# A change to a kernel

A Trainium2 kernel in Tile. Each change is traced through the code before it is run; then its result is given, and at the end why.

## The inputs

From the reference program:

~~~python
D_MODEL = 1024
BATCH = 1
SEQ = 1024
DEPTH = 1
ATT_HEADS = 8
ATT_KV_HEADS = 2
ATT_HEAD_DIM = 64
ATT_GROUP = ATT_HEADS // ATT_KV_HEADS
WINDOW = 128
ATT_BLOCK = 128
RET_HEADS = 4
RET_KEY_DIM = 128
RET_VAL_DIM = 256
RET_CHUNK = 128
D_FF = -(-8 * D_MODEL // (3 * 256)) * 256
EPS = 1e-6
ATT_Q_W = ATT_HEADS * ATT_HEAD_DIM
ATT_KV_W = ATT_KV_HEADS * ATT_HEAD_DIM
RET_QK_W = RET_HEADS * RET_KEY_DIM
RET_V_W = RET_HEADS * RET_VAL_DIM
IN_WIDTHS = (ATT_Q_W, ATT_KV_W, ATT_KV_W, RET_QK_W, RET_QK_W, RET_V_W, RET_V_W, D_MODEL, D_MODEL)
D_IN = sum(IN_WIDTHS)
kernel_name = "hybrid_swa_sink_alibi_retention_gated_swiglu"
_drawn_inputs = setup_inputs
def setup_inputs(seed: int = 0) -> dict:
    key = jax.random.key(seed)
    ks = jax.random.split(key, 16)
    f32 = jnp.float32
    def w(k, shape, fan_in):
        return jax.random.normal(k, shape, f32) * (fan_in ** -0.5)
    return {
        "x": jax.random.normal(ks[0], (BATCH, SEQ, D_MODEL), f32),
        "norm_mix": 1.0 + 0.02 * jax.random.normal(ks[1], (DEPTH, D_MODEL), f32),
        "w_in": w(ks[2], (DEPTH, D_MODEL, D_IN), D_MODEL),
        "att_sinks": 0.5 * jax.random.normal(ks[3], (DEPTH, ATT_HEADS), f32),
        "ret_gn_gain": 1.0 + 0.02 * jax.random.normal(ks[4], (DEPTH, RET_V_W), f32),
        "w_att_o": w(ks[5], (DEPTH, ATT_Q_W, D_MODEL), ATT_Q_W),
        "w_ret_o": w(ks[6], (DEPTH, RET_V_W, D_MODEL), RET_V_W),
        "w_out": w(ks[7], (DEPTH, D_MODEL, D_MODEL), D_MODEL),
        "norm_ffn": 1.0 + 0.02 * jax.random.normal(ks[8], (DEPTH, D_MODEL), f32),
        "w_gate": w(ks[9], (DEPTH, D_MODEL, D_FF), D_MODEL),
        "w_up": w(ks[10], (DEPTH, D_MODEL, D_FF), D_MODEL),
        "w_down": w(ks[11], (DEPTH, D_FF, D_MODEL), D_FF),
        "final_norm": 1.0 + 0.02 * jax.random.normal(ks[12], (D_MODEL,), f32),
    }
def setup_inputs(seed=0):
    import zlib
    import numpy as np
    out = dict(_drawn_inputs(seed))
    spreads = {}
    factors = {'norm_mix': 3.416,
     'att_sinks': 35.392,
     'ret_gn_gain': 8.0,
     'norm_ffn': 12.333,
     'final_norm': 8.352}
    for name, (base, spread) in spreads.items():
        noise = np.random.default_rng([zlib.crc32(name.encode()), seed]).standard_normal(out[name].shape)
        drawn = base * np.exp(spread * noise) if base else spread * noise
        out[name] = __import__('jax').numpy.asarray(drawn.astype(out[name].dtype))
    for name, factor in factors.items():
        out[name] = (out[name] * factor).astype(out[name].dtype)
    return out
~~~

## The kernel

This version passes the check below. Parts that the changes do not touch are left out, as marked.

~~~python
from contextlib import ExitStack
import numpy as np
import concourse.bass as bass
import concourse.tile as tile
from concourse import mybir
from concourse.masks import make_identity
from concourse._compat import with_exitstack
F32 = mybir.dt.float32
F32R = mybir.dt.float32r
AF = mybir.ActivationFunctionType
ALU = mybir.AluOpType
P = 128
S = 1024
D = 1024
FF = 2816
KD = D // P
NH = 2
HT = S // NH
NB = S // P
NF = FF // P
EPS = 1e-6
@with_exitstack
def trunk(ctx, tc, xT, gmix, gffn, ggn, gfin, sinks, w_in, w_rv, w_att_o, w_ret_o, w_out,
          w_gate, w_up, w_down, c_bias, c_bias0, c_mask, c_mT, c_dt, c_dq, c_dk, outT):
# ... lines 25 to 27 left out
    const = ctx.enter_context(tc.tile_pool(name="const", bufs=1))
    sm = ctx.enter_context(tc.tile_pool(name="sm", bufs=3))
    up = ctx.enter_context(tc.tile_pool(name="up", bufs=NSLOT))
    wst = ExitStack()
    wp = wst.enter_context(tc.tile_pool(name="wp", bufs=4))
    dr = ctx.enter_context(tc.tile_pool(name="dr", bufs=1, space=bass.MemoryType.DRAM))
    pj = ctx.enter_context(tc.tile_pool(name="pj", bufs=4, space=bass.MemoryType.PSUM))
    pa = ctx.enter_context(tc.tile_pool(name="pa", bufs=4, space=bass.MemoryType.PSUM))
    def ut(name, dt=F32):
        return up.tile([P, HT], dt, tag="u", name=name)
    def bank(name):
        return pj.tile([P, 512], F32, tag="pj", name=name)
    def abank(name):
        return pa.tile([P, 512], F32, tag="pa", name=name)
    def cload(src, name, pool=None, dt=F32):
        t = (pool or const).tile(list(src.shape), dt, name=name)
        nc.gpsimd.dma_start(t, src)
        return t
    gmix_s = const.tile([P, KD], F32, name="gmix_s")
    nc.scalar.dma_start(gmix_s, gmix)
    ident = const.tile([P, P], F32, name="ident")
    make_identity(nc, ident)
    ones = const.tile([P, 1], F32, name="ones")
    nc.gpsimd.memset(ones, 1.0)
    mhalf = const.tile([P, 4], F32, name="mhalf")
    nc.gpsimd.memset(mhalf, -0.5)
    d_m1 = dr.tile([KD, NH, P, HT], F32, name="d_m1")
# ... lines 55 to 61 stand in the diff
        nc.scalar.copy(out=hi, in_=raw)
        low(lo, raw, hi, eng)
    def wpart(w, a, b=1024, eng=None):
        hi, lo, raw, src = w
        c = slice(a, min(b, src.shape[1]))
        nc.sync.dma_start(raw[:, c], src[:, c])
        split(raw[:, c], hi[:, c], lo[:, c], eng)
    def wload(src, name, defer=False):
        if len(src.shape) == 3:
            src = src.rearrange("p k c -> p (k c)")
        n = src.shape[1]
        raw = wp.tile([P, 1024], F32, tag="raw", name=name + "_r", bufs=2)
        hi = wp.tile([P, 1024], F32R, tag="whi", name=name + "_h")
        lo = wp.tile([P, 1024], F32R, tag="wlo", name=name + "_l")
        w = hi, lo, raw, src
        if not defer:
            wpart(w, 0)
        return w
    def mm3(ps, wh, wl, xh, xl, start, stop):
        nc.tensor.matmul(ps, lhsT=wh, rhs=xh, start=start, stop=False)
        nc.tensor.matmul(ps, lhsT=wh, rhs=xl, start=False, stop=False)
        nc.tensor.matmul(ps, lhsT=wl, rhs=xh, start=False, stop=stop)
    def proj_half(w, X, half, nk, name):
        wh, wl = w[:2]
        ps = bank(name)
        for k in range(nk):
            c = slice(k * P, (k + 1) * P)
            xh, xl = X[k][half]
            mm3(ps, wh[:, c], wl[:, c], xh, xl, k == 0, k == nk - 1)
        return ps
    def gained(src, g, name):
        hi = ut(name + "_h", F32R)
        lo = ut(name + "_l", F32R)
        nc.scalar.activation(hi, src, AF.Copy, scale=g)
        nc.vector.scalar_tensor_tensor(out=lo, in0=src, scalar=g, in1=hi.bitcast(F32), op0=ALU.mult, op1=ALU.subtract)
        return hi, lo
    def square_acc(acc, src, first, name):
        if first:
            nc.scalar.activation(acc, src, AF.Square)
        else:
# ... lines 102 to 114 stand in the diff
        nc.gpsimd.tensor_tensor(out=r, in0=r, in1=mhalf[:, :nb], op=ALU.pow)
        return r
    def rstd_bcast(r, n, name, bank=bank):
        nb = n // P
        psb = bank(name + "_b")
        for t in range(nb):
            nc.tensor.matmul(psb[:, t * P:(t + 1) * P], lhsT=r[:, t:t + 1].broadcast_to([P, P]), rhs=ident,
                             start=True, stop=True)
        return psb[:, :n]
    xv = xT.rearrange("(k p) (h c) -> k h p c", p=P, h=NH)
    ov = outT.rearrange("(k p) c -> k p c", p=P)
    wz = const.tile([P, 256], mybir.dt.bfloat16, name="wz")
    nc.vector.memset(wz, 0.0)
    pw = abank("warm")
    for a in range(18):
        nc.tensor.matmul(pw[:, :256], lhsT=wz[:, :P], rhs=wz, start=True, stop=True)
    hT = [[None, None] for _ in range(KD)]
    bc1 = [wp.tile([P, HT], F32, name=f"bc1{a}", bufs=1) for a in range(NH)]
    rn = const.tile([P, NB], F32, name="rn")
    wk = wload(w_in[U_AK], "wak", defer=True)
    wv = wload(w_in[U_AV], "wav", defer=True)
    wpart(wk, 0, 256)
    xs = [[None, None] for _ in range(KD)]
    lastx = [None]
    def xload(k, half):
        t = ut(f"x{k}{half}")
        lastx[0] = nc.sync.dma_start(t, xv[k, half])
        xs[k][half] = t
        hT[k][half] = gained(t, gmix_s[:, k:k + 1], f"z{k}{half}")
    def kv_step(ps, w, k, half):
        c = slice(k * P, (k + 1) * P)
        xh, xl = hT[k][half]
        mm3(ps, w[0][:, c], w[1][:, c], xh, xl, k == 0, k == KD - 1)
    W = {}
    pk_, pv_, accs = [], [], []
    region = ExitStack()
    region.enter_context(tc.manual_schedule(engines={mybir.EngineType.SP}))
    for half in range(NH):
        pk_.append(bank(f"ak_p{half}"))
        pv_.append(abank(f"av_p{half}"))
        for k in range(KD):
# ... lines 156 to 166 left out
            else:
                kv_step(pv_[half], wv, k, half)
                if k == 5:
                    rr = [rstd_sum([accs[0]], HT, "rs10", rn[:, 0:4], abank)]
# ... lines 171 to 173 left out
        if half == 1:
            after = ExitStack()
            after.enter_context(tc.issue_after(getattr(lastx[0], "ins", lastx[0])))
            W["q", 0] = wload(w_in[U_AQ], "waq0")
            region.close()
        acc = ut(f"ssq{half}")
# ... lines 180 to 184 left out
    gfin_s = cload(gfin, "gfin_s")
    sink_s = cload(sinks, "sink_s")
    dk_s = cload(c_dk, "dk_s")
    def times_rstd(out, ps, half, scale=None):
# ... lines 189 to 193 left out
    def store(dst, t):
        nc.scalar.dma_start(dst, t)
# ... lines 196 to 203 left out
    with tc.tile_pool(name="kp", bufs=1) as kp:
# ... lines 205 to 262 left out
        def s1(i, half, n2):
# ... lines 264 to 268 left out
            for m in range(2):
# ... lines 270 to 272 left out
                lo = P if n == 0 else 0
# ... lines 274 to 293 left out
            js = slice(4 * n2, 4 * n2 + 4)
# ... lines 295 to 313 left out
        def s2(i, half, n2):
            pt = abank(f"pt{i}{half}{n2}")
            for c in range(4):
                cs = slice(c * P, (c + 1) * P)
                nc.tensor.transpose(pt[:, cs], U[i, half][2][n2][:, cs], ident)
            pair = []
            for d in range(2):
# ... lines 321 to 324 left out
                hi = ut(f"pmh{i}{half}{n2}{d}", F32R)
                lo = ut(f"pml{i}{half}{n2}{d}", F32R)
# ... lines 327 to 329 left out
        def s3(i, half, n2):
            if n2 == 0:
                att[i][half] = ut(f"ath{i}{half}", F32R), ut(f"atl{i}{half}", F32R)
            ah, al = att[i][half]
            po = abank(f"po{i}{half}{n2}")
            for m in range(2):
# ... lines 336 to 338 left out
                for d in ds_:
                    b = n - d
                    bs = slice((b % 4) * P, (b % 4 + 1) * P)
# ... lines 342 to 345 left out
            cs = slice(n2 * 256, (n2 + 1) * 256)
# ... lines 347 to 396 left out
        for half in range(NH):
# ... lines 398 to 405 left out
    RT = {}
# ... lines 407 to 411 left out
        ps = proj_half(W["r" + which, h], hT, half, KD, f"r{which}_p{h}{half}")
# ... lines 413 to 415 left out
    def rv_chunk(h, c2):
        if c2 == 0:
            W["rv", h] = [wload(w_rv[h, s], f"wrv{h}{s}") for s in range(2)]
        ps = bank(f"rv_p{h}{c2}")
        vh = ut(f"rvh{h}{c2}", F32R)
        vl = ut(f"rvl{h}{c2}", F32R)
        for cc in range(2):
            t = 2 * c2 + cc
            oc = slice(cc * 256, (cc + 1) * 256)
            tt = slice((t % 4) * P, (t % 4 + 1) * P)
            for kk in range(KD):
                wh, wl = W["rv", h][kk // 4][:2]
                c = slice((kk % 4) * 256, (kk % 4 + 1) * 256)
                xh, xl = hT[kk][t // 4]
# ... lines 430 to 439 left out
    def r1(h, half):
        qT, kT = RT["q", h, half], RT["k", h, half]
        pk = abank(f"pk{h}{half}")
        ps = abank(f"rs{h}{half}")
        for c in range(4):
            cs = slice(c * P, (c + 1) * P)
            nc.tensor.transpose(pk[:, cs], kT[:, cs], ident)
        for c in range(4):
            cs = slice(c * P, (c + 1) * P)
# ... lines 449 to 452 left out
        hl = ut(f"sTh{h}{half}", F32R), ut(f"sTl{h}{half}", F32R)
# ... lines 454 to 457 left out
        hl = ut(f"qdh{h}{half}", F32R), ut(f"qdl{h}{half}", F32R)
        split(qd, *hl)
        RT["qd", h, half] = hl
    def vch(h, c):
        vh, vl = RT["v", h, c // 2]
        cs = slice((c % 2) * 256, (c % 2 + 1) * 256)
        return vh[:, cs], vl[:, cs]
    def r2a(h, half):
        kh, kl = RT["kn", h, half]
        for c2 in range(2):
            pst = abank(f"rst{h}{half}{c2}")
            cs_ = [c for c in (4 * half + 2 * c2, 4 * half + 2 * c2 + 1) if c < NB - 1]
            for c in cs_:
                cs = slice((c % 4) * P, (c % 4 + 1) * P)
# ... lines 472 to 484 left out
    def r2b(h, half):
        sh, sl = RT["s", h, half]
        qh, ql = RT["qd", h, half]
        ys = []
        for c2 in range(2):
# ... lines 490 to 492 left out
            for cc in range(2):
                c = 4 * half + 2 * c2 + cc
                cs = slice((c % 4) * P, (c % 4 + 1) * P)
# ... lines 496 to 514 left out
    def r3(h, half):
        ys = RT["y", h, half]
# ... lines 517 to 525 left out
    def rg_chunk(b, half):
        if half == 0:
            W["rg", b] = wload(w_in[U_RG + b], f"wrg{b}")
        ps = proj_half(W["rg", b], hT, half, KD, f"rg_p{b}{half}")
        on = ut(f"onr{b}{half}")
# ... lines 531 to 534 left out
        nc.vector.tensor_tensor(out=s, in0=s, in1=on, op=ALU.mult)
        hl = ut(f"reh{b}{half}", F32R), ut(f"rel{b}{half}", F32R)
        split(s, *hl)
        ret[b][half] = hl
    def proj_chunks(h):
        c = [lambda w=w, hf=hf: rqk_chunk(h, hf, w) for w in ("q", "k") for hf in range(NH)]
# ... lines 541 to 543 left out
    rest = [lambda b=b, hf=hf: rg_chunk(b, hf) for b in range(KD) for hf in range(NH)]
    for h in range(4):
# ... lines 546 to 549 left out
        for half in range(NH):
            r1(h, half)
            fl.pop(0)()
            r2a(h, half)
            fl.pop(0)()
            r2b(h, half)
            fl.pop(0)()
            if h == 3:
                fl.pop(0)()
            r3(h, half)
            if h < 3:
                fl.pop(0)()
    for f in rest[8:]:
        f()
    mT = [[None, None] for _ in range(KD)]
    for b in range(KD):
        w = wload(w_ret_o[b], f"wro{b}")
        for half in range(NH):
# ... lines 568 to 573 left out
            nc.vector.tensor_tensor(out=sg, in0=ps, in1=sg, op=ALU.mult)
            nc.vector.tensor_tensor(out=m1, in0=m1, in1=sg, op=ALU.add)
            hl = ut(f"mh{b}{half}", F32R), ut(f"ml{b}{half}", F32R)
            split(m1, *hl)
            mT[b][half] = hl
    gf_ = gffn_s
    hn = [[None, None] for _ in range(KD)]
    bc2 = [ut(f"bc2{half}") for half in range(NH)]
    accs2 = []
    x2t = [[None, None] for _ in range(KD)]
    WO = {}
    def wo_x(b, half):
        t = ut(f"x2{b}{half}")
        nc.sync.dma_start(t, xv[b, half])
        x2t[b][half] = t
    def wo_w(b, half):
        r = fraw(w_out[b].rearrange("p k c -> p (k c)"), f"wout{b}{half}_r")
        WO[b, half] = [fsplit(r[:, c:c + 512], f"wout{b}{half}{c}") for c in (0, 512)]
    def wo_mm(b, half):
        ps = bank(f"wo_p{b}{half}")
        for k in range(KD):
            wh, wl = WO[b, half][k // 4]
# ... lines 596 to 601 stand in the diff
        nc.vector.tensor_tensor(out=t, in0=WO.pop((b, half)), in1=t, op=ALU.add)
        store(d_x2[b, half], t)
        if b == 0:
            accs2.append([ut(f"ssq2{half}")])
        if b < KD - 2:
            square_acc(accs2[half][0], t, b == 0, f"sq2{b}{half}")
        else:
            accs2[half].append(ut(f"sq2{b}{half}"))
            nc.scalar.activation(accs2[half][-1], t, AF.Square)
    def normed(b, half):
        t = x2t[b][half]
        nc.vector.scalar_tensor_tensor(out=t, in0=t, scalar=gf_[:, b:b + 1], in1=bc2[half],
                                       op0=ALU.mult, op1=ALU.mult)
        hn[b][half] = t
    def bc2_store(half, r):
        nc.scalar.copy(out=bc2[half], in_=rstd_bcast(r, HT, f"rs2{half}"))
    NJ = KD // 2
    X7 = {q: [None] * NJ for q in ("b11", "b21", "b22", "t1", "t2", "t3", "t4")}
    def xhi(q, j, t):
        hl = ut(f"X{q}{j}h", F32R), ut(f"X{q}{j}l", F32R)
        nc.scalar.copy(out=hl[0], in_=t)
        X7[q][j] = hl
    def xlo(q, j, t):
        low(X7[q][j][1], t, X7[q][j][0])
    wst.close()
    fst = ExitStack()
    fr = fst.enter_context(tc.tile_pool(name="fr", bufs=1, reuse_waits="tile"))
    fw = fst.enter_context(tc.tile_pool(name="fw", bufs=1, reuse_waits="tile"))
    def fraw(src, name):
        t = fr.tile([P, 1024], F32, tag="fraw", name=name, bufs=4)
        nc.sync.dma_start(t, src)
        return t
    def fsplit(src, name):
        hi = fw.tile([P, 512], F32R, tag="fwh", name=name + "_h", bufs=10)
        lo = fw.tile([P, 512], F32R, tag="fwl", name=name + "_l", bufs=10)
        split(src, hi, lo)
        return hi, lo
    def fsum(a, b, name):
        t = fr.tile([P, 512], F32, tag="fsum", name=name, bufs=4)
        nc.vector.tensor_tensor(out=t, in0=a, in1=b, op=ALU.add)
        return t
    E = mybir.EngineType
    manual = ExitStack()
    manual.enter_context(tc.manual_schedule(engines={E.DVE, E.Activation, E.Pool, E.SP}))
    steps, at = [], {}
    def ahead(k, f):
        at.setdefault(max(k, 0), []).append(f)
    for half in range(NH):
        for b in range(KD):
            k = len(steps)
            ahead(k - 3, lambda b=b, half=half: wo_x(b, half))
# ... lines 653 to 671 stand in the diff
        def raw(self, key):
            c = slice(0, 1024) if key[:2] == "ra" else slice(1024, 2048)
            self.s[key] = fraw(self.src[:, c], f"{self.name}_{key}")
        def cut(self, key, src):
            self.s[key] = fsplit(src, f"{self.name}_{key}")
        def add(self, key, a, b):
            self.s[key] = fsum(a, b, f"{self.name}_{key}")
        def done(self, r, c, t):
            if self.gate:
                s = ut(f"fs{self.p}{r}{c}") if (r, c) == (0, 0) else t
                nc.scalar.activation(s, t, AF.Silu)
                SIL[self.p, r, c] = s
# ... lines 684 to 690 stand in the diff
            b = {2: 1, 3: 5}.get(k, k)
            if get:
# ... lines 693 to 699 stand in the diff
            if k == 1:
                s["p1"] = ut(n + "_p1")
                nc.scalar.copy(out=s["p1"], in_=s["b", 1])
            elif k == 2:
                self.done(0, 0, s["b", 1])
            elif k == 6:
                s["n"] = ut(n + "_n")
                tt(out=s["n"], in0=s["b", 6], in1=s["p1"], op=ALU.subtract)
            elif k == 7:
                s["m"] = ut(n + "_m")
                tt(out=s["m"], in0=s["n"], in1=s["b", 7], op=ALU.add)
            else:
                r, c = {5: (1, 1), 4: (1, 0), 3: (0, 1)}[k]
                t = ut(f"{n}_c{k}")
                if k == 5:
                    tt(out=t, in0=s["m"], in1=s["b", 5], op=ALU.subtract)
                elif k == 4:
                    tt(out=t, in0=s["m"], in1=s["b", 4], op=ALU.add)
                else:
                    tt(out=t, in0=s["b", 5], in1=s["n"], op=ALU.subtract)
                self.done(r, c, t)
        def prep(self, k, rb):
            s = self.s
            if k == 1:
                self.cut("a11", s[rb][:, A11])
            elif k == 2:
                self.cut("a12", s[rb][:, A12])
            elif k == 6:
                self.cut("w2", s["s2"])
            elif k == 7:
                self.cut("w3", s["s3"])
            elif k == 5:
                self.cut("w1", s["s1"])
            elif k == 4:
# ... lines 734 to 736 left out
        def sums(self, k, rb):
            s = self.s
            if k == 1:
                self.add("s1", s["ra"][:, A21], s["ra"][:, A22])
            elif k == 2:
                self.add("s2", s["s1"], s[rb][:, A11])
            elif k == 3:
                self.add("s3", s["ra"][:, A21], s[rb][:, A11])
            else:
                self.add("s4", s["s2"], s[rb][:, A12])
    units = [Unit(w[p], f"f{k}{p}", p, k == "g") for p in range(NF // 2) for w, k in ((w_gate, "g"), (w_up, "u"))]
    NFILL, LEAD = 8, 6
    fsteps = []
    for i in range(NFILL):
        fsteps.append((units[i], 1))
        if i > 0:
            fsteps.append((units[i - 1], 2))
    fsteps.append((units[NFILL - 1], 2))
    for i, u in enumerate(units):
        fsteps += [(u, k) for k in ((6, 7, 5, 4, 3) if i < NFILL else (1, 6, 2, 7, 5, 4, 3))]
    for k, (u, q) in enumerate(fsteps, NWO):
        steps.append((lambda u=u, q=q: u.mm(q), lambda u=u, q=q: u.evac(q)))
        full = u not in units[:NFILL]
        rb = "rb" if full else "rc"
        if q == 1:
            ahead(k - LEAD - 3, lambda u=u: u.raw("rb"))
            if full:
                ahead(k - LEAD - 2, lambda u=u: u.raw("ra"))
                for d, i in ((1, 1), (0, 2), (-1, 3), (-3, 4)):
                    ahead(k - LEAD - d, lambda u=u, i=i: u.sums(i, "rb"))
        if q == 6 and not full:
            ahead(k - LEAD - 4, lambda u=u: u.raw("ra"))
            ahead(k - LEAD - 3, lambda u=u: u.raw("rc"))
            for d, i in ((2, 1), (1, 2), (0, 3), (-2, 4)):
                ahead(k - LEAD - d, lambda u=u, i=i: u.sums(i, "rc"))
        ahead(k - LEAD, lambda u=u, q=q, rb=rb: u.prep(q, "rb" if q in (1, 2) else rb))
    class Items:
        def __init__(self):
            self.l, self.due, self.i = [], [], 0
        def add(self, f):
            self.l.append(f)
        def split(self, q, j, t, d=2):
            n = len(self.l)
            self.due += [(n + d - 1, lambda: xhi(q, j, t())), (n + d + 1, lambda: xlo(q, j, t()))]
        def take(self, n):
            for _ in range(n):
                for f in [f for i, f in self.due if i <= self.i]:
                    f()
                self.due = [(i, f) for i, f in self.due if i > self.i]
                if self.l:
                    self.l.pop(0)()
# ... lines 788 to 792 left out
    for b in range(KD):
        late0.add(lambda b=b: normed(b, 0))
        late0.split("b21" if b % 2 else "b11", b // 2, lambda b=b: hn[b][0])
    T = [[[None] for _ in range(5)] for _ in range(NJ)]
    for j in range(NJ):
        e0, o0, e1, o1 = [lambda j=j, d=d, h=h: hn[2 * j + d][h] for h in range(NH) for d in range(2)]
        t1, t2, t3, t4 = [lambda j=j, i=i: T[j][i][0] for i in range(1, 5)]
        late1.add(lambda j=j: normed(2 * j, 1))
        late1.add(lambda j=j: normed(2 * j + 1, 1))
        late1.add(lambda j=j, a=e0, b=e1: tt2(T[j][1], None, a, b, ALU.subtract))
        late1.add(lambda j=j, a=o1, b=t1: tt2(T[j][2], f"t2_{j}", a, b, ALU.add))
        late1.split("t2", j, t2)
    for j in range(NJ):
        e0, o0, e1, o1 = [lambda j=j, d=d, h=h: hn[2 * j + d][h] for h in range(NH) for d in range(2)]
        t1, t2, t3, t4 = [lambda j=j, i=i: T[j][i][0] for i in range(1, 5)]
        late1.add(lambda j=j, a=e1, b=o1: tt2(T[j][3], None, a, b, ALU.subtract))
        late1.split("t3", j, t3)
        late1.split("t1", j, t1, 3)
    for j in range(NJ):
        e0, o0, e1, o1 = [lambda j=j, d=d, h=h: hn[2 * j + d][h] for h in range(NH) for d in range(2)]
        t1, t2, t3, t4 = [lambda j=j, i=i: T[j][i][0] for i in range(1, 5)]
# ... lines 814 to 960 stand in the diff
    dist = np.where(j <= i, i - j, i + P - j)
    bias = np.zeros((4, P, 2, P), np.float32)
    bias0 = np.zeros((4, P, 2, P), np.float32)
    for a in range(4):
        for g in range(2):
            slope = 2.0 ** -(4 * g + a + 1)
            bias[a, :, g] = -slope * dist
            bias0[a, :, g] = np.where(j <= i, -slope * dist, -1e30)
    mask = np.broadcast_to((j > i)[:, None, :], (P, 2, P)).astype(np.int32)
    mT = np.stack([(j >= i), (j < i)], 1).astype(np.float32)
    dt = np.zeros((P, 4, P), np.float32)
    dq = np.zeros((P, 4, P), np.float32)
# ... lines 973 to 981 left out
def _units(w, cols):
    k = w.shape[0] // P
    n = w.shape[1] // cols
    return w.reshape(k, P, n, cols).transpose(2, 1, 0, 3)
def _quads(w):
    k, n = w.shape[0] // (2 * P), w.shape[1] // (2 * P)
    q = w.reshape(k, 2, P, n, 2, P).transpose(3, 2, 4, 1, 0, 5)[:, :, ::-1]
    return q.reshape(n, P, 4 * k * P)
def _half_units(w, cols):
    u = _units(w, cols)
    n, _, k, _ = u.shape
    return u.reshape(n, P, 2, k // 2, cols).transpose(0, 2, 1, 3, 4)
def _layout(i):
    f = {k: np.asarray(v) for k, v in i.items()}
    W = f["w_in"][0]
# ... lines 997 to 999 left out
    win = np.concatenate([_units(m, P) for m in (ak, av, aq[:, perm], gr, ga, rq, rk, rg)])
    bias, bias0, mask, mT, dt, dq, dk = _consts()
    col = lambda v: v.reshape(-1, P).T
    return {
        "xT": f["x"].reshape(S, D).T,
        "gmix": col(f["norm_mix"][0]),
        "gffn": col(f["norm_ffn"][0]),
        "ggn": col(f["ret_gn_gain"][0]),
        "gfin": col(f["final_norm"]),
        "sinks": np.broadcast_to(f["att_sinks"], (P, 8)),
        "w_in": win,
        "w_rv": _half_units(rv, 256),
        "w_att_o": _units(f["w_att_o"][0][perm], P),
        "w_ret_o": _units(f["w_ret_o"][0], P),
# ... lines 1014 to 1020 stand in the diff
    import concourse.bacc as bacc
    from concourse.bass_utils import run_bass_kernel_spmd
    nc = bacc.Bacc("TRN2", target_bir_lowering=False, num_devices=1)
    arrays, args = {}, []
    for name, a in _layout(inputs).items():
        a = np.ascontiguousarray(a)
        arrays[f"in_{name}_dram"] = a
        args.append(nc.dram_tensor(f"in_{name}_dram", a.shape, mybir.dt.from_np(a.dtype), kind="ExternalInput").ap())
    out = nc.dram_tensor("out_0_dram", (D, S), F32, kind="ExternalOutput").ap()
    with tile.TileContext(nc) as tc:
        with tc.manual_schedule(engines={mybir.EngineType.PE}):
            trunk(tc, *args, out)
    r = run_bass_kernel_spmd(nc, [arrays], core_ids=[0])
    return np.ascontiguousarray(r.results[0]["out_0_dram"].T).reshape(1, S, D)
~~~

## The check

Each version is built for the chip and then run in the instruction-level simulator with its race detector on. The run must end, and the outputs must be finite and agree with the reference within bounds. A version can fail by a data race, a semaphore race, a deadlock, NaN or inf, wrong values, a read of memory that it has not written, or a refusal by the build. The simulator fills memory that was never written with NaN and refuses most reads of bytes that still belong to an earlier tile. Tile gives a tile its slot at its first write; tiles of one tag take their slots in the order in which the code first writes them, while other ready work may be reordered; a deadlock over slots is found when the kernel is built.

## Change 1, to the kernel above

~~~diff
--- before.py
+++ after.py
@@ -55,7 +55,8 @@
     d_gr = dr.tile([KD, NH, P, HT], F32, name="d_gr")
     d_on = dr.tile([KD, NH, P, HT], F32, name="d_on")
     d_x2 = dr.tile([KD, NH, P, HT], F32, name="d_x2")
-    d_a = dr.tile([NF, NH, P, HT], F32, name="d_a")
+    d_X = dr.tile([7, NF // 2, P, HT], F32, name="d_X")
+    d_S = dr.tile([2, KD // 2, P, NF // 2 * P], F32, name="d_S")
     def low(out, raw, hi, eng=None):
         (eng or nc.vector).tensor_tensor(out=out, in0=raw, in1=hi.bitcast(F32), op=ALU.subtract)
     def split(raw, hi, lo, eng=None):
@@ -102,13 +103,22 @@
             sq = ut(name)[:, :src.shape[1]]
             nc.scalar.activation(sq, src, AF.Square)
             nc.gpsimd.tensor_tensor(out=acc, in0=acc, in1=sq, op=ALU.add)
+    between = []
+    def tick():
+        if between:
+            between.pop(0)()
+    def rstd_mms(accs, n, name, bank=bank):
+        pss = bank(name + "_s")
+        return pss, [lambda t=t, a=a, acc=acc: nc.tensor.matmul(
+            pss[:, t:t + 1], lhsT=acc[:, t * P:(t + 1) * P], rhs=ones, start=a == 0, stop=a == len(accs) - 1,
+            skip_group_check=True) for t in range(n // P) for a, acc in enumerate(accs)]
     def rstd_sum(accs, n, name, r=None, bank=bank):
+        pss, mms = rstd_mms(accs, n, name, bank)
+        for f in mms:
+            f()
+        return rstd_end(pss, n, name, r)
+    def rstd_end(pss, n, name, r=None):
         nb = n // P
-        pss = bank(name + "_s")
-        for t in range(nb):
-            for a, acc in enumerate(accs):
-                nc.tensor.matmul(pss[:, t:t + 1], lhsT=acc[:, t * P:(t + 1) * P], rhs=ones,
-                                 start=a == 0, stop=a == len(accs) - 1)
         if r is None:
             r = sm.tile([P, 4], F32, tag="rstd", name=name + "_r")[:, :nb]
         nc.vector.tensor_scalar(out=r, in0=pss[:, :nb], scalar1=1.0 / D, scalar2=EPS, op0=ALU.mult, op1=ALU.add)
@@ -596,6 +606,8 @@
             c = slice(k % 4 * P, (k % 4 + 1) * P)
             xh, xl = mT[k][half]
             mm3(ps, wh[:, c], wl[:, c], xh, xl, k == 0, k == KD - 1)
+            tick()
+            tick()
         WO[b, half] = ps
     def wo_evac(b, half):
         t = x2t[b][half]
@@ -653,19 +665,34 @@
             ahead(k - 2, lambda b=b, half=half: wo_w(b, half))
             steps.append((lambda b=b, half=half: wo_mm(b, half), lambda b=b, half=half: wo_evac(b, half)))
     NWO = len(steps)
-    def product(ps, w, q, start, stop):
-        for j in range(NJ):
-            xh, xl = X7[q][j]
+    def product(ps, w, xs, start, stop):
+        for j, (xh, xl) in enumerate(xs):
             c = slice(j * P, (j + 1) * P)
-            nc.tensor.matmul(ps, lhsT=w[0][:, c], rhs=xh, start=start and j == 0, stop=False,
-                             skip_group_check=True)
-            nc.tensor.matmul(ps, lhsT=w[0][:, c], rhs=xl, start=False, stop=False, skip_group_check=True)
-            nc.tensor.matmul(ps, lhsT=w[1][:, c], rhs=xh, start=False, stop=stop and j == NJ - 1,
-                             skip_group_check=True)
+            for i, (a, x) in enumerate(((0, xh), (0, xl), (1, xh))):
+                nc.tensor.matmul(ps, lhsT=w[a][:, c], rhs=x, start=start and j == 0 and i == 0,
+                                 stop=stop and j == len(xs) - 1 and i == 2, skip_group_check=True)
+                tick()
     A21, A22 = slice(0, 512), slice(512, 1024)
     A11, A12 = A21, A22
-    SIL = {}
+    SIL, AT = {}, {}
     held, now = [], [0]
+    QN = ["b11", "b21", "t2", "t3", "t4", "t1", "b22"]
+    def keep(q, p, t, d):
+        held.append((now[0] + d, lambda: store(d_X[QN.index(q), p], t)))
+    def token_sums(p, i):
+        if i == 0:
+            t1, t3 = ut(f"a1{p}"), AT[p, 0, 1]
+            nc.vector.tensor_tensor(out=t1, in0=AT[p, 0, 0], in1=t3, op=ALU.subtract)
+            nc.vector.tensor_tensor(out=t3, in0=t3, in1=AT[p, 1, 1], op=ALU.subtract)
+            AT[p, "t1"] = t1
+            keep("t1", p, t1, 2)
+            keep("t3", p, t3, 2)
+        else:
+            t2, t4 = ut(f"a2{p}"), AT[p, 1, 0]
+            nc.vector.tensor_tensor(out=t2, in0=AT[p, 1, 1], in1=AT[p, "t1"], op=ALU.add)
+            nc.vector.tensor_tensor(out=t4, in0=t4, in1=t2, op=ALU.subtract)
+            keep("t2", p, t2, 2)
+            keep("t4", p, t4, 2)
     class Unit:
         def __init__(self, src, name, p, gate):
             self.src, self.name, self.p, self.gate, self.s = src, name, p, gate, {}
@@ -684,7 +711,12 @@
             else:
                 s = SIL.pop((self.p, r, c))
                 nc.vector.tensor_tensor(out=s, in0=t, in1=s, op=ALU.mult)
-                held.append((now[0] + 3, lambda: store(d_a[2 * self.p + r, c], s)))
+                AT[self.p, r, c] = s
+                if (r, c) != (0, 1):
+                    keep({(0, 0): "b11", (1, 1): "b22", (1, 0): "b21"}[r, c], self.p, s, 3)
+                else:
+                    for i in range(2):
+                        held.append((now[0] + 1 + i, lambda i=i: token_sums(self.p, i)))
         def mm(self, k):
             s, n = self.s, self.name
             get = {1: bank, 6: abank, 7: abank, 5: bank, 4: abank}.get(k)
@@ -693,7 +725,7 @@
                 s["b", k] = get(f"{n}_{k}")
             w, q = {1: ("a11", "b11"), 2: ("a12", "b21"), 3: ("w4", "b22"), 4: ("a22", "t4"), 5: ("w1", "t1"),
                     6: ("w2", "t2"), 7: ("w3", "t3")}[k]
-            product(s["b", b], s[w], q, k not in (2, 3), True)
+            product(s["b", b], s[w], X7[q], k not in (2, 3), True)
         def evac(self, k):
             s, n = self.s, self.name
             tt = nc.vector.tensor_tensor
@@ -814,147 +846,231 @@
         late1.add(lambda j=j, a=o0, b=t2: tt2(T[j][4], None, a, b, ALU.subtract))
         late1.split("t4", j, t4)
         late1.split("b22", j, o1, 3)
-    r2 = [None, None]
+    NG, NM = NF // 2, KD // 2
+    PIECES = [range(0, 4), range(4, 8), range(8, 11)]
+    STAGES = list(zip((1, 2, 6, 7, 4, 5, 3), QN))
+    ND = len(steps)
+    XD = {q: [None] * NG for q in QN}
+    XR, DW, DB, SB = {}, {}, {}, {}
+    x2 = [[None, None] for _ in range(KD)]
+    blk = lambda i: slice(i * NG * P, (i + 1) * NG * P)
+    W21, W22, W11, W12 = [w_down[:, :, blk(i)] for i in range(4)]
+    def x_load(q, j):
+        if (q, j) == ("b11", NG - 1):
+            XR[q, j] = AT[j, 0, 0]
+            return
+        t = ut(f"r{q}{j}")
+        nc.sync.dma_start(t, d_X[QN.index(q), j])
+        XR[q, j] = t
+    def x_hi(q, j):
+        hl = ut(f"D{q}{j}h", F32R), ut(f"D{q}{j}l", F32R)
+        nc.scalar.copy(out=hl[0], in_=XR[q, j])
+        XD[q][j] = hl
+    def x_lo(q, j):
+        low(XD[q][j][1], XR.pop((q, j)), XD[q][j][0])
+    def dw_raw(k, m, pc):
+        js = PIECES[pc]
+        n = len(js) * P
+        c = slice(js[0] * P, js[0] * P + n)
+        a = fr.tile([P, 1024], F32, tag="fraw", name=f"dr{k}{m}{pc}", bufs=4)
+        src = {1: [W11], 2: [W12], 6: [W21, W22], 7: [W21, W11], 4: [W22], 5: [d_S[0]], 3: [d_S[1], W12]}[k]
+        for i, w in enumerate(src):
+            nc.sync.dma_start(a[:, i * 512:i * 512 + n], w[m, :, c])
+        r = [a[:, i * 512:i * 512 + n] for i in range(len(src))]
+        if k == 6:
+            b = fr.tile([P, 1024], F32, tag="fraw", name=f"ds{k}{m}{pc}", bufs=4)
+            nc.sync.dma_start(b[:, :n], W11[m, :, c])
+            r.append(b[:, :n])
+        DW[k, m, pc] = r
+    def dw_sum(k, m, pc):
+        r = DW[k, m, pc]
+        c = slice(PIECES[pc][0] * P, (PIECES[pc][-1] + 1) * P)
+        for i in range(1, len(r)):
+            t = fr.tile([P, 512], F32, tag="fsum", name=f"dt{k}{m}{pc}{i}", bufs=4)[:, :len(PIECES[pc]) * P]
+            nc.vector.tensor_tensor(out=t, in0=r[0], in1=r[i], op=ALU.add)
+            r[0] = t
+            if k == 6:
+                held.append((now[0] + 2, lambda i=i, t=t: store(d_S[i - 1, m, :, c], t)))
+    def dw_cut(k, m, pc):
+        r = DW.pop((k, m, pc))[0]
+        n = len(PIECES[pc]) * P
+        hi = fw.tile([P, 512], F32R, tag="fwh", name=f"dwh{k}{m}{pc}", bufs=10)[:, :n]
+        lo = fw.tile([P, 512], F32R, tag="fwl", name=f"dwl{k}{m}{pc}", bufs=10)[:, :n]
+        split(r, hi, lo)
+        SB[k, m, pc] = hi, lo
+    def d_mm(k, q, m, pc, cs):
+        b = {2: 1, 3: 5}.get(k, k)
+        if pc == 0 and k not in (2, 3):
+            DB[b, m] = (bank if b in (1, 5) else abank)(f"d{b}_{m}")
+        xs_ = [(h[:, cs], l[:, cs]) for h, l in (XD[q][j] for j in PIECES[pc])]
+        product(DB[b, m][:, cs], SB[k, m, pc], xs_, pc == 0 and k not in (2, 3), pc == 2)
+    def x2load(b, half):
+        t = ut(f"y{b}{half}")
+        nc.sync.dma_start(t, d_x2[b, half])
+        x2[b][half] = t
+    N_, acc3 = {}, [None, None]
+    def d_square(t, half):
+        if acc3[half] is None:
+            acc3[half] = ut(f"ssq3{half}")
+            square_acc(acc3[half], t, True, "")
+        else:
+            square_acc(acc3[half], t, False, f"sq3{half}")
+    def d_evac(k, m, cs):
+        tt = nc.vector.tensor_tensor
+        ps = DB[{2: 1, 3: 5}.get(k, k), m]
+        x11, x12, x21, x22 = x2[2 * m][0], x2[2 * m][1], x2[2 * m + 1][0], x2[2 * m + 1][1]
+        if k == 1:
+            N_[m] = ut(f"dn{m}")
+            nc.scalar.copy(out=N_[m], in_=ps)
+        elif k == 2:
+            tt(out=x11, in0=ps, in1=x11, op=ALU.add)
+            d_square(x11, 0)
+        elif k == 6:
+            tt(out=N_[m], in0=ps, in1=N_[m], op=ALU.subtract)
+            tt(out=x12, in0=x12, in1=N_[m], op=ALU.subtract)
+        elif k == 7:
+            tt(out=N_[m], in0=ps, in1=N_[m], op=ALU.add)
+            tt(out=x21, in0=x21, in1=N_[m], op=ALU.add)
+            tt(out=x22, in0=x22, in1=N_[m], op=ALU.add)
+        elif k == 4:
+            tt(out=x21, in0=ps, in1=x21, op=ALU.add)
+            d_square(x21, 0)
+        elif k == 5:
+            tt(out=x22, in0=x22, in1=ps, op=ALU.subtract)
+            d_square(x22, 1)
+        else:
+            tt(out=x12[:, cs], in0=ps[:, cs], in1=x12[:, cs], op=ALU.add)
+            if cs == FULL:
+                d_square(x12, 1)
+            else:
+                sq = ut(f"sq3l{m}{cs.start}")[:, :256]
+                nc.scalar.activation(sq, x12[:, cs], AF.Square)
+                sq3.setdefault(cs.start, []).append(sq)
+    FULL, LOW, HIGH = slice(0, HT), slice(0, 256), slice(256, HT)
+    sq3 = {}
+    for si, (k, q) in enumerate(STAGES):
+        runs = [(m, FULL) for m in range(NM)]
+        if k == 3:
+            runs = [(0, FULL), (1, FULL), (2, LOW), (3, LOW), (2, HIGH), (3, HIGH)]
+        for ri, (m, cs) in enumerate(runs):
+            for pc in range(3):
+                t = len(steps)
+                i = 3 * ri + pc
+                if cs != HIGH:
+                    ahead(t - LEAD - (3 if k == 6 else 2), lambda a=(k, m, pc): dw_raw(*a))
+                    ahead(t - LEAD - 1, lambda a=(k, m, pc): dw_sum(*a))
+                    ahead(t - LEAD, lambda a=(k, m, pc): dw_cut(*a))
+                if si + 1 < len(STAGES) and i < NG:
+                    nq = STAGES[si + 1][1]
+                    ahead(t, lambda a=(nq, i): x_load(*a))
+                    ahead(t + 2, lambda a=(nq, i): x_hi(*a))
+                    ahead(t + 3, lambda a=(nq, i): x_lo(*a))
+                if pc == 0:
+                    for b, half in {2: [(0, 0)], 6: [(0, 1)], 7: [(1, 0), (1, 1)]}.get(k, []):
+                        ahead(t - 1, lambda b=2 * m + b, half=half: x2load(b, half))
+                steps.append((lambda a=(k, q, m, pc, cs): d_mm(*a),
+                              (lambda a=(k, m, cs): d_evac(*a)) if pc == 2 else lambda: None))
+    for j in range(NG):
+        ahead(ND - 6 + j // 3, lambda j=j: x_load("b11", j))
+        ahead(ND - 5 + j // 3, lambda j=j: x_hi("b11", j))
+        ahead(ND - 4 + j // 3, lambda j=j: x_lo("b11", j))
+    def finish(psb, half, cs, bs, post=held):
+        n = cs.stop - cs.start
+        o = ut(f"o{bs[0]}{half}{cs.start}").rearrange("p (b c) -> p b c", c=n)
+        for d, b in enumerate(bs):
+            nc.vector.scalar_tensor_tensor(out=o[:, d], in0=x2[b][half][:, cs], scalar=gfin_s[:, b:b + 1],
+                                           in1=psb, op0=ALU.mult, op1=ALU.mult)
+        f = lambda: out_dma(nc.sync, o, half, cs, bs)
+        if post is None:
+            f()
+        else:
+            post.append((now[0] + 1, f))
+    def out_dma(eng, o, half, cs, bs):
+        step = bs[1] - bs[0] if len(bs) > 1 else 1
+        c0 = half * HT + cs.start
+        eng.dma_start(ov[bs[0]:bs[-1] + 1:step, :, c0:c0 + cs.stop - cs.start].rearrange("b p c -> p b c"), o[:, :len(bs)])
+    pre, post = {}, {}
+    def stats(k, accs, n, name, use, bank=bank, gap=1):
+        box = []
+        def q():
+            box.append(rstd_mms(accs(), n, name, bank))
+            between.extend(box[0][1])
+        def e():
+            while between:
+                tick()
+            box.append(rstd_end(box[0][0], n, name))
+        pre.setdefault(k, []).append(q)
+        post.setdefault(k, []).append(e)
+        post.setdefault(k + gap, []).append(lambda: use(box[1]))
+    stats(KD + 1, lambda: accs2[0], HT, "rs20", lambda r: bc2_store(0, r))
+    stats(NWO + 1, lambda: accs2[1], HT, "rs21", lambda r: bc2_store(1, r))
+    fin = []
+    def fin_half0(r):
+        psb = rstd_bcast(r, HT, "rs30", abank)
+        fin.extend([lambda b=b: finish(psb, 0, FULL, [b]) for b in range(KD)])
+    def fin_low(r):
+        psb = rstd_bcast(r, 256, "rs31", abank)
+        fin.extend([lambda b=b: finish(psb, 1, LOW, [b, b + 2]) for b in (0, 1, 4, 5)])
+    NL = len(steps)
+    K4 = ND + 5 * 12
+    stats(K4 + 3, lambda: [acc3[0]], HT, "rs30", fin_half0, abank)
+    stats(NL - 5, lambda: [acc3[1][:, LOW]] + sq3[0], 256, "rs31", fin_low, abank)
     for k, (mm, evac) in enumerate(steps):
         now[0] = k
         for f in at.get(k, []):
             f()
+        for f in pre.get(k, []):
+            f()
         mm()
         evac()
-        if k == KD + 1:
-            r2[0] = rstd_sum(accs2[0], HT, "rs20")
-        if k == KD + 2:
-            bc2_store(0, r2[0])
+        for f in post.get(k, []):
+            f()
         if k >= KD + 2:
             late0.take(3)
-        if k == NWO + 1:
-            r2[1] = rstd_sum(accs2[1], HT, "rs21")
-        if k == NWO + 2:
-            bc2_store(1, r2[1])
         if k >= NWO + 2:
             late1.take(3)
-        while held and (held[0][0] <= k or k == len(steps) - 1):
-            held.pop(0)[1]()
+        if fin and (k >= NL - 4 or k % 2):
+            fin.pop(0)()
+        due = [f for d, f in held if d <= k]
+        held[:] = [(d, f) for d, f in held if d > k]
+        for f in due:
+            f()
+    n = 256
+    ys = {}
+    for b in (3, 5, 7):
+        y = ut(f"fy{b}")[:, :n]
+        nc.scalar.activation(y, x2[b][1][:, HIGH], AF.Copy, scale=gfin_s[:, b:b + 1])
+        ys[b] = y
+    nb = n // P
+    sqs = [acc3[1][:, HIGH]] + sq3[256]
+    pss = [abank(f"rs3l{t}") for t in range(nb)]
+    r = sm.tile([P, 4], F32, tag="rstd", name="rs3l_r")[:, :nb]
+    for a, acc in enumerate(sqs):
+        for t in range(nb):
+            nc.tensor.matmul(pss[t][:, :1], lhsT=acc[:, t * P:(t + 1) * P], rhs=ones,
+                             start=a == 0, stop=a == len(sqs) - 1)
+    for t in range(nb):
+        nc.vector.tensor_scalar(out=r[:, t:t + 1], in0=pss[t][:, :1], scalar1=1.0 / D, scalar2=EPS,
+                                op0=ALU.mult, op1=ALU.add)
+    nc.gpsimd.tensor_tensor(out=r, in0=r, in1=mhalf[:, :nb], op=ALU.pow)
+    for f in fin:
+        f()
+    for _, f in held:
+        f()
+    psb = rstd_bcast(r, n, "rs3l", abank)
+    rb = ut("rb3")[:, :n]
+    nc.scalar.copy(out=rb, in_=psb)
+    finish(psb, 1, HIGH, [0, 2], None)
+    finish(psb, 1, HIGH, [4, 6], None)
+    finish(psb, 1, HIGH, [1], None)
+    for bs in ([3], [5, 7]):
+        o = ut(f"o3l{bs[0]}").rearrange("p (b c) -> p b c", b=2)
+        for d, b in enumerate(bs):
+            nc.gpsimd.tensor_tensor(out=o[:, d], in0=ys[b], in1=rb, op=ALU.mult)
+        out_dma(nc.scalar, o, 1, HIGH, bs)
     manual.close()
     fst.close()
-    ar = ctx.enter_context(tc.tile_pool(name="ar", bufs=8, reuse_waits="tile"))
-    wp = ctx.enter_context(tc.tile_pool(name="wp2", bufs=4, reuse_waits="tile"))
-    x2 = [[None, None] for _ in range(KD)]
-    def x2load(b, half):
-        t = ut(f"y{b}{half}")
-        nc.sync.dma_start(t, d_x2[b, half])
-        x2[b][half] = t
-    def aload(f, halves=range(NH)):
-        res = []
-        for half in halves:
-            t = ar.tile([P, HT], F32, tag="ar", name=f"ar{f}{half}", bufs=8)
-            nc.sync.dma_start(t, d_a[f, half])
-            hl = ut(f"fah{f}{half}", F32R), ut(f"fal{f}{half}", F32R)
-            split(t, *hl)
-            res.append(hl)
-        return res
-    def down(n_, w, aT, b, c0, n, name):
-        half = c0 // HT
-        cs = slice(c0 % HT, c0 % HT + n)
-        ps = abank(f"d_p{name}{b}{c0}")[:, :n]
-        for j in range(n_):
-            ah, al = aT[j][half]
-            wh, wl = w(j)
-            mm3(ps, wh, wl, ah[:, cs], al[:, cs], j == 0, j == n_ - 1)
-        t = x2[b][half][:, cs]
-        nc.vector.tensor_tensor(out=t, in0=ps, in1=t, op=ALU.add)
-        return t
-    def finish(psb, c0, n, b0, nb, dma=None):
-        half = c0 // HT
-        cs = slice(c0 % HT, c0 % HT + n)
-        o = ut(f"o{b0}{c0}").rearrange("p (b c) -> p b c", c=n)
-        for d in range(nb):
-            nc.vector.scalar_tensor_tensor(out=o[:, d], in0=x2[b0 + d][half][:, cs], scalar=gfin_s[:, b0 + d:b0 + d + 1],
-                                           in1=psb, op0=ALU.mult, op1=ALU.mult)
-        nc.sync.dma_start(ov[b0:b0 + nb, :, c0:c0 + n].rearrange("b p c -> p b c"), o[:, :nb])
-    f0 = 0
-    for size in GROUPS:
-        fs = list(range(f0, f0 + size))
-        f0 += size
-        if f0 == size:
-            aT = [aload(f, (0,)) + [None] for f in fs]
-            for half in range(NH):
-                for b in range(KD):
-                    w = wload(w_down[b, :, fs[0]:fs[-1] + 1, :], f"wd{f0}{b}{half}")
-                    x2load(b, half)
-                    down(size, lambda j: [x[:, j * P:(j + 1) * P] for x in w[:2]], aT, b, half * HT, HT, str(f0))
-                    if half == 0 and b < size:
-                        aT[b][1] = aload(fs[b], (1,))[0]
-            continue
-        aT = [aload(f) for f in fs]
-        if fs[-1] < NF - 1:
-            for b in range(KD):
-                w = wload(w_down[b, :, fs[0]:fs[-1] + 1, :], f"wd{f0}{b}")
-                for half in range(NH):
-                    down(size, lambda j: [x[:, j * P:(j + 1) * P] for x in w[:2]], aT, b, half * HT, HT, str(f0))
-            continue
-        wd = []
-        for f in fs:
-            raw, hi, lo = [wp.tile([P, 1024], F32 if g == "raw" else F32R, tag=g, name=f"wl{f}{g}", bufs=2 if g == "raw" else 4)
-                           for g in ("raw", "whi", "wlo")]
-            nc.sync.dma_start(raw.rearrange("p (b c) -> p b c", c=P), w_down[:, :, f, :].rearrange("b p c -> p b c"))
-            split(raw, hi, lo)
-            wd.append((hi, lo))
-        pend, late = None, []
-        for c0, n in ((0, HT), (HT, 256), (HT + 256, 256)):
-            acc = ut(f"ssq3{c0}")[:, :n]
-            sqs = [acc]
-            for b in range(KD):
-                t = down(size, lambda j: [x[:, b * P:(b + 1) * P] for x in wd[j][:2]], aT, b, c0, n, str(f0))
-                if b < KD - 2:
-                    square_acc(acc, t, b == 0, f"sq3{b}{c0}")
-                else:
-                    sq = ut(f"sq3{b}{c0}")[:, :n]
-                    nc.scalar.activation(sq, t, AF.Square)
-                    sqs.append(sq)
-                if pend and b == 3:
-                    pr = rstd_sum(pend[0], pend[2], f"rs3{pend[1]}")
-                if pend and b == 5:
-                    psb = rstd_bcast(pr, pend[2], f"rs3{pend[1]}")
-                    w = min(HT // pend[2], 2)
-                    late += [(psb, pend[1], pend[2], bb, w) for bb in range(0, KD, w)]
-                if late and b < KD - 1:
-                    finish(*late.pop(0))
-                    if late and n == HT:
-                        finish(*late.pop(0))
-            pend = sqs, c0, n
-        c0 = HT + 256
-        ys = []
-        for b in (5, 6, 7):
-            y = ut(f"fy{b}")[:, :n]
-            nc.scalar.activation(y, x2[b][NH - 1][:, HT - n:], AF.Copy, scale=gfin_s[:, b:b + 1])
-            ys.append(y)
-        nb = n // P
-        pss = [bank(f"rs3l{t}") for t in range(nb)]
-        r = sm.tile([P, 4], F32, tag="rstd", name="rs3l_r")[:, :nb]
-        for a, acc in enumerate(sqs):
-            for t in range(nb):
-                nc.tensor.matmul(pss[t][:, :1], lhsT=acc[:, t * P:(t + 1) * P], rhs=ones,
-                                 start=a == 0, stop=a == len(sqs) - 1)
-        for t in range(nb):
-            nc.vector.tensor_scalar(out=r[:, t:t + 1], in0=pss[t][:, :1], scalar1=1.0 / D, scalar2=EPS,
-                                    op0=ALU.mult, op1=ALU.add)
-        nc.gpsimd.tensor_tensor(out=r, in0=r, in1=mhalf[:, :nb], op=ALU.pow)
-        while late:
-            finish(*late.pop(0))
-        psb = rstd_bcast(r, n, f"rs3{c0}")
-        rb = ut("rb3")[:, :n]
-        nc.scalar.copy(out=rb, in_=psb)
-        finish(psb, c0, n, 0, 2)
-        finish(psb, c0, n, 2, 2)
-        finish(psb, c0, n, 4, 1)
-        for b0, w in ((5, 1), (6, 2)):
-            o = ut(f"o3l{b0}").rearrange("p (b c) -> p b c", b=2)
-            for d in range(w):
-                nc.gpsimd.tensor_tensor(out=o[:, d], in0=ys[b0 - 5 + d], in1=rb, op=ALU.mult)
-            nc.scalar.dma_start(ov[b0:b0 + w, :, c0:c0 + n].rearrange("b p c -> p b c"), o[:, :w])
 NSLOT = 70
-GROUPS = [7, 6, 6, 3]
 def _consts():
     i = np.arange(P)[:, None]
     j = np.arange(P)[None, :]
@@ -1014,7 +1130,7 @@
         "w_out": _units(f["w_out"][0], P),
         "w_gate": _quads(f["w_gate"][0]),
         "w_up": _quads(f["w_up"][0]),
-        "w_down": _units(f["w_down"][0], P),
+        "w_down": _quads(f["w_down"][0]),
         "c_bias": bias, "c_bias0": bias0, "c_mask": mask, "c_mT": mT, "c_dt": dt, "c_dq": dq, "c_dk": dk,
     }
 def kernel(**inputs):
~~~

### Trace

1. Hunks in order.
- `d_a` becomes `d_X` (7,11,P,512) and `d_S` (2,4,P,1408), both DRAM.
- `rstd_sum` is split into `rstd_mms`/`rstd_end`, with a `between` list drained by `tick`.
- `wo_mm` gains two ticks per k.
- `product` takes an operand list, and ticks.
- `keep`, `token_sums` and `AT` are new; they use tag "u".
- `done` keeps gated outputs in `AT`.
- `Unit.mm` passes `X7[q]`.
- The down projection becomes Winograd stages over tags fraw, fsum, fwh, fwl, pj, pa and u.
- `held` is drained by due date; the tail is rewritten; `GROUPS` goes.
- `w_down` is laid out by `_quads`.

2. Layout of `w_down`. `_quads` on (2816,1024) gives k=11, n=4, so the array is (4,128,5632). `blk(i)` is 1408 wide, which is `NG*P`. The transpose with `[:, :, ::-1]` puts output-column parity 1 first and input-row parity inside it: blocks A21, A22, A11, A12. `W21, W22, W11, W12` has that order. Shapes agree.

3. Does the algebra hold? t1=B11-B12, t3=B12-B22, t2=B22+t1, t4=B21-t2. The weight sums are s1=W21+W22, s2=s1+W11, s3=W21+W11, s4=s2+W12. Output (0,1) is s1·t1 + s4·B22 - (s2·t2 - W11·B11). The A21 and A22 terms cancel, leaving W11·B12 + W12·B22, which is right. In `d_evac`, k=6 subtracts n from x12 and k=3 adds bank 5, matching. `d_S[0]` and `d_S[1]` hold s1 and s2, as stages 5 and 3 read them.

4. In-place overwrite: can `token_sums` i=1 write t4 over `AT[p,1,0]` before b21 is stored? Product 4 is at step s, so `keep` is due at s+3. Product 3 is at s+1, so i=1 is due at `now+1+1` = s+3 as well. `due` follows list order and the b21 entry was appended first. The store is traced before the overwrite, and Tile tracks the write after read. Appends made while `due` runs go to `held` after it has been rebuilt, so none is lost.

5. PSUM statistics. In `rstd_mms` the loop is t outer, accumulator inner, each column group closing before the next starts. The interleaved ticks write another bank from `bank(...)`. Two open groups do not share a bank, so the clearing of bits over the whole bank, which the Trainium skill's PSUM page describes, does no harm here. `e` drains `between` before `rstd_end`.

6. Slots of tag "u". `up` has `NSLOT = 70`, unchanged. Which tiles are live in the FFN units? `xhi` allocates two `ut` tiles per (q, j): 7 names × `NJ`=4 × 2 = 56. Every unit up to the last reads all of them through `product(..., X7[q], ...)`, so none is released before unit 21. That leaves 14.

7. Are all 56 written early? The printed `late1` adds are 4·4 + 4 + 4 = 24, taken three at a time from NWO+2, so about eight steps plus the few due splits. The fill is 8 + 7 + 1 = 16 steps, so unit 0 starts k=6 at NWO+16. `Items.take`'s tail is left out, but unit 0's products themselves need t2, t3, t1, t4 and b22 in steps NWO+16 to NWO+20. Through k=4 the only name not yet consumed is b22, whose splits are queued beside t4's and which the very next product reads.

8. What else is live after the fill? Each of the eight fill units ran k=1: `s["p1"] = ut(n + "_p1")`, eight tiles. Each gate ran k=2: `s = ut(f"fs...")`, four tiles for p=0..3. Each up unit ran k=2 too: `SIL.pop`, multiply in place, then `AT[self.p, r, c] = s`.
Before the change the tile died with its store three steps later. Now `token_sums(p, 0)` reads `AT[p, 0, 0]`, and it is only queued by that up unit's `done(0, 1, ...)`, after its k=3. So four AT tiles stay live past the fill.

9. Run unit 0 (gate, p=0) by hand.
- k=6: n is written and p1 of unit 0 dies: 7 p1 + 4 AT + n = 12.
- k=7: m, 13.
- k=5: c5, which becomes `SIL[0,1,1]` in place, 14. The total is 56 + 14 = 70, full.
- k=4: `t = ut(...)` is written from m and bank 4. n is still needed by k=3, m is read by this instruction, c5 is waiting for the up unit. This is tile 71.
Before the change the same point was 67.

10. Could a slot come free some other way? The seven p1 tiles wait for later units' k=6 evacuations; the AT tiles wait for `token_sums`; c5 waits for unit 1's multiply. All are traced later on DVE, and `manual_schedule(engines={E.DVE, E.Activation, E.Pool, E.SP})` keeps DVE in code order. X7 waits for PE products that need PSUM banks evacuated by that same DVE stream. The first write of c4 therefore waits on releases behind itself.

11. Is the margin only one tile, and might b22 be unwritten? Check unit 1 (up, p=0) at k=4. There are 6 p1, 4 AT with (0,0) included, SIL (1,1), (1,0), (0,1), and n, m, c4; c5 has died in its multiply. That is 16, and all X7 exist since unit 0's k=3 read b22. 56 + 16 = 72. `AT[0,0,0]` waits for this unit's k=3 plus one step. So even if step 9 were spared by b22, this point exceeds 70 by two. The old count here was 68, consistent with a passing parent.

12. Remaining places. In the tail, `fin` and `held` are flushed, and `x2` is loaded before each evacuation by `ahead(t - 1)`. The pieces are 512, 512 and 384 columns, fitting half a fraw tile. `out_dma` with step 2 for [0,2] gives blocks 0 and 2, as intended. Nothing earlier than step 9 fails.

13. Weighing. Algebra, layout, store order and bank use close. The live set of "u" outgrows its 70 slots once `AT[p,0,0]` of the four filled pairs is kept for `token_sums`, with DVE order fixed, so no schedule escapes. The forecast is a slot deadlock found as the kernel is built.

Verdict before the run: it deadlocks (chance of passing: 7 in 100).

### Result

The version deadlocked.

~~~text
DeadlockException: Deadlock detected!
Tile fg2_ra_8248 (needed by I-8249, InstDMACopy from kernel.py::644) is waiting for a slot of tag 'fraw' of pool 'fr' (bufs=4); all of that tag's slots are held by fg1_ra_8029, fg1_rc_8052, fu1_ra_8139, fu1_rc_8162.
Tile fg0_c4_8111 (needed by I-8112, InstTensorTensor from kernel.py::749) is waiting for a slot of tag 'u' of pool 'up' (bufs=70); all of that tag's slots are held by Xb110h_7328, Xb110l_7329, Xb111h_7383, Xb111l_7384, Xb112h_7441, Xb112l_7442, Xb113h_7451, Xb113l_7452, Xb210h_7378, Xb210l_7379, Xb211h_7388, Xb211l_7389, Xb212h_7446, Xb212l_7447, Xb213h_7499, Xb213l_7500, Xb220h_7870, Xb220l_7871, Xb221h_7899, Xb221l_7900, Xb222h_7907, Xb222l_7908, Xb223h_7915, Xb223l_7916, Xt10h_7814, Xt10l_7815, Xt11h_7822, Xt11l_7823, Xt12h_7852, Xt12l_7853, Xt13h_7861, Xt13l_7862, Xt20h_7679, Xt20l_7680, X [cut]
If the tiles on a line above must be live at the same time, raise bufs= for their tag or give some of them another tag.
  line 1146, in kernel: with tile.TileContext(nc) as tc:
~~~

## Trying a fix

Step 9 of the trace already found it: fg0_c4_8111 is the 71st tile of tag 'u' (bufs=70), with four AT tiles kept since the fill. The holder list is cut among the X names; the fraw line stands ahead of it. A repair must free those four.

~~~diff
--- before.py
+++ after.py
@@ -716,4 +716,7 @@
                     keep({(0, 0): "b11", (1, 1): "b22", (1, 0): "b21"}[r, c], self.p, s, 3)
                 else:
+                    if self.p < NFILL // 2:
+                        AT[self.p, 0, 0] = ut(f"ab{self.p}")
+                        nc.sync.dma_start(AT[self.p, 0, 0], d_X[QN.index("b11"), self.p])
                     for i in range(2):
                         held.append((now[0] + 1 + i, lambda i=i: token_sums(self.p, i)))
@@ -891,5 +894,5 @@
             r[0] = t
             if k == 6:
-                held.append((now[0] + 2, lambda i=i, t=t: store(d_S[i - 1, m, :, c], t)))
+                held.append((now[0] + 1, lambda i=i, t=t: store(d_S[i - 1, m, :, c], t)))
     def dw_cut(k, m, pc):
         r = DW.pop((k, m, pc))[0]
~~~

Reloading b11 from d_X lets the four tiles die with their stores; the recounted peak is 68 of 70. Storing d_S one step earlier closes a hidden fsum cycle at ND+20: dw_sum needs a slot whose store follows a Square waiting on DVE behind dw_sum. The reload joins the SP queue, where the fraw loads ahead of it wait only on earlier releases. Left-out lines and further down-projection counts remain the risk. Chance of passing: 77 in 100.

The patched version passed the check.

The run passes with both edits in place, so it bears out that the four tiles were the reported fault, but it does not show that freeing them suffices without the `d_S` edit; the patched version was not run on a chip. The patch cures the fault and gives up four products kept on chip, each now reloaded from `d_X`. "A repair must free those four" overstates: step 11's peak of 72 exceeds 70 by two. The `d_S` edit, meant to break the fsum cycle, was tested only with the reload, so that cycle is read from the code, not proven.

## Why change 1 failed

The deciding rule, in the message and the check's terms, is that a first write needs a free slot; with DVE kept in code order, a release that needs DVE work traced behind a DVE write cannot supply it. Before the change each product died with its store three steps later, which kept the count under `NSLOT`. The same rule covers `dw_sum`, by the code alone: a slot may not hang on a store that ACT issues behind a Square whose input DVE writes only after that `dw_sum`.

On a chip. The build stops while the instructions are being ordered, so no program exists and nothing reaches a chip.

The trace in hindsight. The trace's forecast was right, and step 9 decided it. Steps 9 and 11 hold on recount, the parent's 67 and 68 included. Step 7 leaned on the left-out tail of `Items.take`; the message settles its doubt, listing the b22 tiles among the holders. The trace did not foresee the 'fraw' wait. Step 12 looked for other places without counting the fsum slots around ND+20; no run tested that point alone. The algebra and store order of steps 3 and 4 concern lines that the patched version keeps.

To carry over. When a change makes a result wait for a later consumer instead of dying at its store, recount that tag's live tiles at each first write within the longer life. After a software-pipelined fill, include every filled unit's held tiles, and check whether their releasing reads come later on an engine kept in code order.
